# A change to a kernel

A Trainium2 kernel in raw Bass. Each change is traced through the code before it is run; then its result is given, and at the end why.

## The inputs

From the reference program:

~~~python
D_MODEL = 1024
BATCH = 1
SEQ = 1024
DEPTH = 2
GRID_W = 64
CTX_LEN = 256
HEAD_DIM = 64
EPS = 1e-6
NEG_INF = -1e30
A_HEADS = 8
A_KV_HEADS = 2
A_GROUP = A_HEADS // A_KV_HEADS
A_WINDOW = 128
A_BLOCK = 128
A_WIDTH = A_HEADS * HEAD_DIM
A_KV_WIDTH = A_KV_HEADS * HEAD_DIM
ROPE_BASE = 10000.0
B_GROUPS = 4
B_WIDTH = B_GROUPS * HEAD_DIM
CONV_W = 3
R_HEADS = 4
R_WIDTH = R_HEADS * HEAD_DIM
R_CHUNK = 128
F_GROUPS = 4
F_WIDTH = F_GROUPS * HEAD_DIM
N_BRANCH = 4
IN_NAMES = ("a_q", "a_k", "a_v", "a_z", "b_u", "b_b", "b_c", "b_z", "r_q", "r_k", "r_v", "r_z", "f_u", "f_z", "merge")
IN_SIZES = (A_WIDTH, A_KV_WIDTH, A_KV_WIDTH, A_WIDTH, B_WIDTH, B_WIDTH, B_WIDTH, B_WIDTH,
            R_WIDTH, R_WIDTH, R_WIDTH, R_WIDTH, F_WIDTH, F_WIDTH, N_BRANCH * D_MODEL)
IN_WIDTH = sum(IN_SIZES)
CTX_KV_NAMES = ("a_k", "a_v", "r_k", "r_v")
kernel_name = "hybrid_gated_branch_diffusion_trunk"
_drawn_inputs = setup_inputs
def setup_inputs(seed: int = 0) -> dict:
    key = jax.random.key(seed)
    ks = jax.random.split(key, 18)
    f32 = jnp.float32
    def nrm(k, shape, scale):
        return jax.random.normal(k, shape, f32) * scale
    decay_base = jnp.log(2.0 ** (5.0 + jnp.arange(R_HEADS, dtype=f32)) - 1.0)
    return {
        "x": nrm(ks[0], (BATCH, SEQ, D_MODEL), 1.0),
        "c": nrm(ks[1], (BATCH, D_MODEL), 1.0),
        "ctx": nrm(ks[2], (BATCH, CTX_LEN, D_MODEL), 1.0),
        "c_ctx": nrm(ks[3], (D_MODEL,), 1.0),
        "w_ada": nrm(ks[4], (DEPTH, D_MODEL, 3 * D_MODEL), 0.5 * D_MODEL ** -0.5),
        "b_ada": nrm(ks[5], (DEPTH, 3 * D_MODEL), 0.02),
        "norm_pre": 1.0 + nrm(ks[6], (DEPTH, D_MODEL), 0.05),
        "norm_post": 1.0 + nrm(ks[7], (DEPTH, D_MODEL), 0.05),
        "w_in": nrm(ks[8], (DEPTH, D_MODEL, IN_WIDTH), D_MODEL ** -0.5),
        "attn_sink": nrm(ks[9], (DEPTH, A_HEADS), 0.5),
        "conv_w": nrm(ks[10], (DEPTH, CONV_W, B_WIDTH), CONV_W ** -0.5),
        "conv_b": nrm(ks[11], (DEPTH, B_WIDTH), 0.02),
        "ret_decay": decay_base + nrm(ks[12], (DEPTH, 2, R_HEADS), 0.1),
        "w_o_attn": nrm(ks[13], (DEPTH, A_WIDTH, D_MODEL), A_WIDTH ** -0.5),
        "w_o_conv": nrm(ks[14], (DEPTH, B_WIDTH, D_MODEL), B_WIDTH ** -0.5),
        "w_o_ret": nrm(ks[15], (DEPTH, R_WIDTH, D_MODEL), R_WIDTH ** -0.5),
        "w_o_fourier": nrm(ks[16], (DEPTH, F_WIDTH, D_MODEL), F_WIDTH ** -0.5),
        "w_out": nrm(ks[17], (DEPTH, D_MODEL, D_MODEL), D_MODEL ** -0.5),
    }
def setup_inputs(seed=0):
    import zlib
    import numpy as np
    out = dict(_drawn_inputs(seed))
    spreads = {}
    factors = {'norm_post': 2.73, 'attn_sink': 8.0, 'conv_b': 8.0}
    for name, (base, spread) in spreads.items():
        noise = np.random.default_rng([zlib.crc32(name.encode()), seed]).standard_normal(out[name].shape)
        drawn = base * np.exp(spread * noise) if base else spread * noise
        out[name] = __import__('jax').numpy.asarray(drawn.astype(out[name].dtype))
    for name, factor in factors.items():
        out[name] = (out[name] * factor).astype(out[name].dtype)
    return out
~~~

## The kernel

This version passes the check below. Parts that the changes do not touch are left out, as marked.

~~~python
from contextlib import ExitStack
import concourse.bass as bass
from concourse import mybir
import numpy as np
F32 = mybir.dt.float32
F32R = mybir.dt.float32r
BF16 = mybir.dt.bfloat16
ALU = mybir.AluOpType
ACT = mybir.ActivationFunctionType
AX = mybir.AxisListType
P = 128
D = 1024
KT = D // P
SEQ = 1024
CTX = 256
DEPTH = 2
GRID_W = 64
HD = 64
# ... lines 19 to 21 left out
RH = 4
# ... lines 23 to 26 left out
LOOK = 3
ADA_COLS = 3 * D // UNIT
STAGED = 4
SBUF_START = 16512
A_Q, A_K, A_V, A_Z, B_U, B_B, B_C, B_Z, R_Q, R_K, R_V, R_Z, F_U, F_Z, MERGE = (
    0, 4, 5, 6, 10, 12, 14, 16, 18, 20, 22, 24, 26, 28, 30)
Z_A, Z_B, Z_R, Z_F, ZT = 0, 4, 6, 8, 10
FILL = (R_Z, R_Z + 1, F_Z, F_Z + 1)
# ... lines 35 to 37 left out
        self.layer, self.ctx, self.full = layer, ctx, full
# ... lines 39 to 42 left out
        self.NT = self.T // P
# ... lines 44 to 47 left out
        self.opens = ctx and layer == 0
        self.done = 0 if ctx else 1
class Count:
    def __init__(self, eng):
        self.eng, self.n, self.i, self.per = eng, {}, None, {}
    def now(self, name, more=0):
        v = self.n.get(name, 0) + more
        if self.i is not None and self.per.get(name):
            return self.i * self.per[name] + v
        return v
    def take(self, name, by=1):
        self.n[name] = self.n.get(name, 0) + by
        return self.now(name)
    def up(self, name, by=1):
        self.n[name] = self.n.get(name, 0) + by
        return by
    def skip(self, name, by):
        self.n[name] = self.n.get(name, 0) + by
    def loop(self, times, body, **per):
        before = dict(self.n)
# ... lines 68 to 75 left out
def tables():
# ... lines 77 to 108 left out
    small = np.concatenate([np.ones((P, 2), np.float32), (P - 1 - i).astype(np.float32), i.astype(np.float32)], 1)
    out["small"] = small
    return out
def trunk(nc, a, out):
    with ExitStack() as ctx:
        def at(name, shape, offset, dt=F32):
            words = int(np.prod(shape[1:])) * (1 if dt != BF16 else 0.5)
            assert SBUF_START + 4 * (offset + words) <= 229368, name
            return nc.alloc_sbuf_tensor_at(name, shape, dt, offset=SBUF_START + 4 * offset)
        hT = [at("hT_hi", [P, KT, SEQ], 0, F32R), at("hT_lo", [P, KT, SEQ], 8192, F32R)]
        Z = 16384
# ... lines 120 to 124 left out
        W = RAW + 6144
# ... lines 126 to 134 left out
        ident = const("ident", [P, P])
# ... lines 136 to 140 left out
        small = const("small", [P, 4])
        cT = const("cT", [P, 2, KT])
        sT = const("silu_cT", [P, 2, KT])
# ... lines 144 to 147 left out
        lg = const("log_gamma", [P, 2 * RH])
# ... lines 149 to 153 left out
        stat = const("token_stats", [P, 3, 8])
        n_stat = const("norm_stats", [P, 3, 8])
        soft = const("softmax_stats", [P, 4, 4])
# ... lines 157 to 167 stand in the diff
        n_sum = at("ada_sum", [P, 2, 3 * KT], Z + 4192)
        n_bias = at("ada_biasT", [P, 3 * KT], Z + 4240)
        n_post = at("norm_postT", [P, KT], Z + 4264)
        n_gate = at("ada_gateT", [P, 2, KT], Z + 4272)
        n_gate_row = at("ada_gate_row", [P, P], Z + 4288)
        x_keep = at("x_tile_kept", [P, 4, D], Z)
        c_late = at("c_tile_late", [P, 2, D], W + 8192)
# ... lines 175 to 181 stand in the diff
        q_next = at("a_q_split_next", [P, 2, SEQ], W + 15368, F32R)
        q_last = [at(f"a_q_split_last{n}", [P, 512], place, F32R) for n, place in enumerate(
            (Z + 3584, Z + 4096, Z + 4608, Z + 9728))]
        rope_a = at("rope_a", [P, 2, SEQ], W + 13312)
        kx = at("a_kT", [P, 2, 2, SEQ], W + 4096, F32R)
# ... lines 187 to 237 left out
        sq_junk = at("square_junk", [P, 512], Z + 3072)
        sq_junk_late = at("square_junk_late", [P, 512], Z + 4608)
        tmp_blk = [at(f"merge_tmp{b}", [P, 4, 512], Z + b * ZT * 512) for b in range(2)]
        gp_blk = [at(f"gate_row{b}", [P, D], Z + b * ZT * 512 + 2048) for b in range(2)]
        assert Const.top - 0 <= 53210, Const.top
        ps = ctx.enter_context(nc.psum_tensor("ps", [P, 8, 512], F32))
        x_mid = nc.dram_tensor("x_mid", (SEQ, D), F32, kind="Internal").ap()
        c_mid = nc.dram_tensor("c_mid", (CTX, D), F32, kind="Internal").ap()
        gate_rows = nc.dram_tensor("gate_rows", (DEPTH, 2, D), F32, kind="Internal").ap()
        names = (
# ... lines 248 to 254 stand in the diff
            "score", "sink_col", "max", "prob", "one_over", "over_wide", "over_turned", "over_saved", "weighed", "pv",
            "pT_turned0", "pT_turned1", "pT_turned2", "pT_high0", "pT_high1", "pT_high2", "pT_low0", "pT_low1", "pT_low2",
            "a_split_high", "a_split", "v_high", "q_sum", "q_high", "out_low", "out_sum", "gated",
            "ret_exp", "scanned", "ret_qx", "k_turned", "kz", "inc", "inc_saved", "sT", "sc", "ret_y", "ret_y_saved",
# ... lines 259 to 264 left out
        sem = {n: ctx.enter_context(nc.semaphore(n)) for n in names}
        landed = [ctx.enter_context(nc.semaphore(f"w_landed{r}")) for r in range(HEAD_RING)]
        x_in = [ctx.enter_context(nc.semaphore(f"x_in{t}")) for t in range(SEQ // P)]
        ada_in = [ctx.enter_context(nc.semaphore(f"w_ada_in{k}")) for k in range(KT)]
# ... lines 269 to 281 left out
        for layer in range(DEPTH):
# ... lines 283 to 346 left out
        def token_tile(p, t):
            if p.late:
                return c_late[:, t, :]
            if p.kept:
                return x_keep[:, t, :] if t < p.TB else x_post[:, 2 * (t - p.TB):2 * (t - p.TB) + 2, :].rearrange("p h n -> p (h n)")
            if p.ctx or t < p.TB:
                return x_tile[:, t, :] if p.ctx else x_first[:, t, :]
            return x_spare[t - p.TB][:, :, 256:512]
# ... lines 355 to 375 left out
        def _(eng):
# ... lines 377 to 379 left out
            def free_from(u):
# ... lines 381 to 383 left out
                elif u < HEAD_RING and u >= RING:
                    eng.wait_ge(sem["mod_cols"], 1)
                elif u >= HEAD_RING:
                    eng.wait_ge(sem["w_split"], lows + RING - HEAD_RING)
            def load(source, shape=None):
                src = source() if callable(source) else source
# ... lines 390 to 397 left out
                if r < RING:
                    eng.dma_start(dst, src).then_inc(landed[r], tally.up(f"w_landed{r}", 16))
                    return
                for half in range(2):
                    if shape == k4:
                        part, place = src[:, 2 * half:2 * half + 2, :], dst[:, half, :].rearrange("p (k n) -> p k n", n=P)
                    else:
                        part, place = src[:, half, :] if shape else src[:, half * 256:(half + 1) * 256], dst[:, half, :]
                    eng.dma_start(place, part).then_inc(landed[r], tally.up(f"w_landed{r}", 16))
# ... lines 407 to 413 left out
            def cols(w, k0, col, kk=4):
                at_ = slice(col, col + P) if isinstance(col, int) else bass.ds(eng.snap(col), P)
                return w[k0 * P:(k0 + kk) * P, at_].rearrange("(k p) n -> p k n", p=P)
            def tiles(l, first, count):
                w = a["w_in"][l]
                def body(i):
                    for t in range(2):
# ... lines 421 to 433 stand in the diff
                        load(a["dft_c"][:, n * P:(n + 1) * P, :].rearrange("c p n -> p c n"), {"c": 2, "n": 256})
                    return
                for odd in range(2):
# ... lines 437 to 439 left out
            def merge(p, b):
                l = p.layer
# ... lines 442 to 451 left out
                def stage(n):
                    col, k = n // KT, n % KT
                    eng.wait_ge(sem["ada_free"], n + 1)
                    eng.dma_start(n_stage[n % STAGED][:, :], a["w_ada"][l + 1][k * P:(k + 1) * P, col * UNIT:(col + 1) * UNIT]).then_inc(
# ... lines 456 to 464 left out
            for p in passes:
                l = p.layer
                if not p.full:
# ... lines 468 to 476 stand in the diff
                fourier(p)
                for b in range(p.NB):
                    merge(p, b)
        @block.gpsimd
        def _(eng):
# ... lines 482 to 510 left out
            def attention(p):
                pairs, turned_before = p.NT * 4, tally.now("over_turned")
# ... lines 513 to 555 left out
            first = 0
# ... lines 557 to 568 left out
        def _(eng):
# ... lines 570 to 574 left out
            def mm(dst, lhsT, rhs, start, stop):
                return eng.matmul(dst, lhsT, rhs, start=start, stop=stop)
# ... lines 577 to 580 left out
            def three(dst, a_hi, a_lo, b_hi, b_lo, start, stop):
                mm(dst, a_hi, b_hi, start, False)
                mm(dst, a_hi, b_lo, False, False)
                return mm(dst, a_lo, b_hi, False, stop)
            def modulation(l):
# ... lines 586 to 599 stand in the diff
                eng.wait_ge(sem["hT_pre"], tally.take("hT_pre"))
                for t in range(p.TB):
                    last = eng.transpose(ps[:, bank, t * P:(t + 1) * P],
                                         token_cols(p, b * p.TB + t, k), ident[:, :])
                last.then_inc(sem["turned"], tally.up("turned"))
# ... lines 605 to 610 stand in the diff
                    eng.wait_ge(sem[name], tally.now(name))
                slots = []
                for n in range(4):
# ... lines 614 to 617 left out
                    for k in range(4):
                        w = slice(k * P, (k + 1) * P)
# ... lines 620 to 685 left out
            def turn_values(p, t, before):
# ... lines 687 to 689 left out
                src = buf[raw_no[p.n, t] % 2]
# ... lines 691 to 694 left out
            def attention(p):
# ... lines 696 to 722 left out
                pairs, probs = len(steps) // 2, tally.now("prob")
                def turn_over(g):
# ... lines 725 to 729 left out
                    eng.transpose(ps[:, 6, 2 * P:3 * P], over_cols[p.s][:, g % 2, :], ident[:, :]).then_inc(
# ... lines 731 to 744 left out
                def values(g, c):
# ... lines 746 to 756 left out
                    for j in range(2 * c, 2 * c + chunk(p, qb, c)):
                        v = vx[:, lo + j, kv, :, :] if j < hi - lo else vc[:, j - (hi - lo), kv, :, :]
                        mm(dst, v, pT_hi[:, j, heads_of(g), :], j == 0, False)
                        last = mm(dst, v, pT_lo[:, j, heads_of(g), :], False, j == count - 1)
# ... lines 761 to 763 left out
                for g in range(pairs + 3):
                    if g < pairs:
                        scores(2 * g)
# ... lines 767 to 774 stand in the diff
                        turn_over(g - 2)
                    if 0 < g <= pairs:
                        turn(g - 1, 2)
                        turn(g - 1, 0)
                        turn(g - 1, 1)
            def late_keys(after, p):
                eng.wait_ge(sem["raw_free"], 2 + raw_no[after.n, A_V] + 1)
                for i, n in enumerate(outside_in(p)):
                    for j in range(2):
                        last = eng.transpose(ps[:, 4 + i, j * P:(j + 1) * P], rk_late[:, j, n * P:(n + 1) * P], ident[:, :])
# ... lines 785 to 793 left out
            def ret_scores(p, i):
# ... lines 795 to 799 left out
                last.then_inc(sem["sT"], tally.up("sT"))
# ... lines 801 to 872 left out
            def latent_fourier(p):
                for j in range(2):
                    eng.wait_ge(sem["folded"], tally.take("folded"))
                    for x in range(p.heads):
                        side, rows = x // 2, slice(x % 2 * P, (x % 2 + 1) * P)
                        for c in range(2):
                            cols = slice(j * 256 + c * P, j * 256 + (c + 1) * P)
# ... lines 880 to 967 left out
                            eng.wait_ge(sem["hT_pre"], tally.now("hT_pre", 4))
# ... lines 969 to 993 left out
            for p in passes:
# ... lines 995 to 1006 left out
                if p.ctx:
                    norm(p)
                    pe_goes_on(eng, tally)
                    eng.wait_ge(sem["hT_pre"], tally.now("hT_pre", 4))
# ... lines 1011 to 1021 left out
                    project(p, 4)
                stage_end(eng, tally, "pe")
# ... lines 1024 to 1029 stand in the diff
                fill = filler(p)
                fill_in(fill, 2 * p.NB)
                turn_values(p, R_V, A_V)
# ... lines 1033 to 1047 left out
        def _(eng):
# ... lines 1049 to 1058 left out
            def act(dst, src, func=ACT.Copy, **kw):
                return eng.activation(dst, src, func, **kw)
            def split_high(count):
                for _ in range(count):
                    if split[0] >= total_units:
                        return
                    u, r = split[0], split[0] % RING
                    split[0] += 1
                    eng.wait_ge(landed[raw_slot(u)], tally.take(f"w_landed{raw_slot(u)}", 16 if raw_slot(u) < RING else 32))
# ... lines 1068 to 1080 stand in the diff
                eng.dma_start(sink[:, :], a["attn_sink"][l:l + 1, :].partition_broadcast(P).rearrange("p a n -> p (a n)")).then_inc(sem["small_in"], tally.up("small_in", 16))
                eng.dma_start(decay[:, :], a["ret_decay"][l:l + 1].rearrange("a d h -> a (d h)").partition_broadcast(P)
                     .rearrange("p a n -> p (a n)")).then_inc(sem["small_in"], tally.up("small_in", 16))
            def log_gamma(step):
                if step == 0:
                    eng.wait_ge(sem["log_one"], tally.take("log_one"))
                    act(lt[:, 1, :], lt[:, 0, :], ACT.Exp, scale=-1.0).then_inc(sem["log_exp"], tally.up("log_exp"))
                elif step == 1:
                    eng.wait_ge(sem["log_one"], tally.take("log_one"))
                    act(lt[:, 3, :], lt[:, 2, :], ACT.Ln).then_inc(sem["log_ln"], tally.up("log_ln"))
                else:
                    eng.wait_ge(sem["log_gamma"], tally.take("log_gamma"))
                    for d in range(2):
                        act(zeta[:, d, :], lg[:, d * RH:(d + 1) * RH], ACT.Exp, scale=small[:, 2 + d:3 + d]).then_inc(sem["act_own"], tally.up("act_own"))
# ... lines 1095 to 1111 stand in the diff
                eng.dma_start(dst, src if len(dst.shape) == 2 else src.rearrange("p (a n) -> p a n", n=256)).then_inc(
                    x_in[t], tally.up(f"x_in{t}", 16))
            def tokens(p, b):
                for t in range(b * p.TB, (b + 1) * p.TB):
                    load_tokens(p, t)
            def square(p, t):
                eng.wait_ge(x_in[t], tally.now(f"x_in{t}"))
                if tally.now("square"):
                    eng.wait_ge(sem["square"], tally.now("square"))
                junk = n_sq_late[:, :, :] if p.layer else n_sq[:, :, 256:512] if p.ctx else n_sq_first[:, :, :]
# ... lines 1122 to 1128 left out
            def squares(p, b):
                for t in range(b * p.TB, (b + 1) * p.TB):
                    square(p, t)
                root(p, b)
            def high(p, b, k):
                eng.wait_ge(sem["hT_pre"], tally.take("hT_pre"))
# ... lines 1135 to 1139 left out
            def evacuate(p, t, dst, func=ACT.Copy, **kw):
# ... lines 1141 to 1150 left out
                first = 6 + tile_no[p.n, t] % 2 if p.late else fill_bank(p, t) if t in FILL else 2 * (tile_no[p.n, t] % 2)
                act(dst, banks(first, p), func, **kw).then_inc(sem["proj_out"], tally.up("proj_out"))
            def queries_high(p, t):
                src = buf[raw_no[p.n, A_Q + t] % 2]
# ... lines 1155 to 1163 left out
                            last.then_inc(sem["act_own"], tally.up("act_own"))
# ... lines 1165 to 1184 left out
                eng.activation(kc[:, :, 0, :], kd_c[:, :, :], ACT.Copy).then_inc(sem["act_own"], tally.up("act_own"))
# ... lines 1186 to 1191 left out
            def attention(p):
# ... lines 1193 to 1227 left out
                pairs = len(steps) // 2
# ... lines 1229 to 1246 left out
                    act(xi[:, h, :], r_tab[:, 4, :], ACT.Exp, scale=lgd[:, h:h + 1]).then_inc(sem["act_own"], tally.up("act_own"))
                for h in range(RH):
                    act(r_e[:, h, 0, :], r_tab[:, 0, :], ACT.Exp, scale=lg[:, h:h + 1]).then_inc(sem["act_own"], tally.up("act_own"))
                    act(r_e[:, h, 1, :], r_tab[:, 2, :], ACT.Exp, scale=lg[:, RH + h:RH + h + 1]).then_inc(sem["ret_exp"], tally.up("ret_exp"))
            def states(p):
                if p.full:
                    tile_range(p, FILL[0], FILL[0] + 1)
                into, first = ret_store(p)[3], 6 if p.late else 2
# ... lines 1255 to 1264 left out
                def squares(i):
                    eng.wait_ge(sem["ret_mean"], tally.take("ret_mean"))
                    for h in range(RH):
                        if tally.now("ret_square"):
                            eng.wait_ge(sem["ret_square"], tally.now("ret_square"))
                        act(r_sq[:, :], r_y[:, order[i], h, :], ACT.Square,
                            accum_out=r_stat[:, 3, order[i] * RH + h:order[i] * RH + h + 1]).then_inc(
                                sem["ret_square"], tally.up("ret_square"))
# ... lines 1273 to 1278 left out
                            sem["act_own"], tally.up("act_own"))
# ... lines 1280 to 1312 left out
                eng.wait_ge(sem["gate_out"], tally.now("gate_out"))
# ... lines 1314 to 1408 left out
                        sem["gate_out"], tally.up("gate_out", 16))
# ... lines 1410 to 1424 left out
                    act(stat[:, 2, 0:p.TB], stat[:, 1, 4:4 + p.TB], ACT.Sqrt).then_inc(sem["act_own"], tally.up("act_own"))
                    eng.wait_ge(sem["act_own"], tally.now("act_own"))
# ... lines 1427 to 1456 left out
            for p in passes:
# ... lines 1458 to 1484 left out
                sink_column(p, 0)
                if p.kept:
                    states(passes[p.n - 1])
# ... lines 1488 to 1493 stand in the diff
                decay_tables()
                tile_range(p, B_B, R_Q)
# ... lines 1496 to 1517 left out
        def _(eng):
            tally = Count(eng)
            eng.sem_inc(sem["hT_pre"], tally.up("hT_pre", 4))
# ... lines 1521 to 1528 left out
            def tt(dst, x, y, op=ALU.mult):
                return eng.tensor_tensor(dst, x, y, op)
            def constants():
                eng.wait_ge(sem["const_in"], tally.take("const_in", 48))
                eng.tensor_copy(ident_r[:, :], ident[:, :]).then_inc(sem["dve_own"], tally.up("dve_own"))
                eng.tensor_copy(mask_r[:, :, :], m_mask[:, :, :]).then_inc(sem["dve_own"], tally.up("dve_own"))
                eng.wait_ge(sem["dve_own"], tally.now("dve_own"))
            def log_gamma(step):
                if step:
                    log_gamma_next(step)
                    return
                eng.tensor_scalar(lt[:, 1, :], decay[:, :], -1.0, None, ALU.mult).then_inc(sem["dve_own"], tally.up("dve_own"))
                eng.wait_ge(sem["dve_own"], tally.now("dve_own"))
                tt(lt[:, 0, :], decay[:, :], lt[:, 1, :], ALU.max).then_inc(sem["log_one"], tally.up("log_one"))
            def log_gamma_next(step):
                if step == 3:
                    eng.wait_ge(sem["zeta_exp"], tally.take("zeta_exp"))
                    eng.tensor_scalar(zeta[:, :, :], zeta[:, :, :], SCALE, None, ALU.mult).then_inc(sem["dve_own"], tally.up("dve_own"))
# ... lines 1547 to 1550 left out
                eng.wait_ge(sem["log_exp"], tally.take("log_exp"))
                eng.tensor_scalar(lt[:, 2, :], lt[:, 1, :], 1.0, None, ALU.add).then_inc(sem["log_one"], tally.up("log_one"))
                eng.wait_ge(sem["log_one"], tally.now("log_one"))
                eng.tensor_scalar(lt[:, 4, :], lt[:, 2, :], -1.0, None, ALU.add).then_inc(sem["dve_own"], tally.up("dve_own"))
                eng.wait_ge(sem["dve_own"], tally.now("dve_own"))
                tt(lt[:, 4, :], lt[:, 1, :], lt[:, 4, :], ALU.subtract).then_inc(sem["dve_own"], tally.up("dve_own"))
                eng.wait_ge(sem["dve_own"], tally.now("dve_own"))
                eng.reciprocal(lt[:, 5, :], lt[:, 2, :]).then_inc(sem["dve_own"], tally.up("dve_own"))
                eng.wait_ge(sem["dve_own"], tally.now("dve_own"))
                tt(lt[:, 4, :], lt[:, 4, :], lt[:, 5, :]).then_inc(sem["dve_own"], tally.up("dve_own"))
                eng.wait_ge(sem["dve_own"], tally.now("dve_own"))
            def log_gamma_last():
                eng.wait_ge(sem["log_ln"], tally.take("log_ln"))
                tt(lt[:, 4, :], lt[:, 4, :], lt[:, 3, :], ALU.add).then_inc(sem["dve_own"], tally.up("dve_own"))
                eng.wait_ge(sem["dve_own"], tally.now("dve_own"))
                eng.tensor_scalar(lt[:, 5, :], decay[:, :], 0.0, None, ALU.min).then_inc(sem["dve_own"], tally.up("dve_own"))
                eng.wait_ge(sem["dve_own"], tally.now("dve_own"))
                tt(lg[:, :], lt[:, 5, :], lt[:, 4, :], ALU.subtract).then_inc(sem["dve_own"], tally.up("dve_own"))
                eng.wait_ge(sem["dve_own"], tally.now("dve_own"))
                eng.tensor_copy(lgd[0:HD, :], lg[0:HD, 0:RH]).then_inc(sem["dve_own"], tally.up("dve_own"))
                eng.wait_ge(sem["dve_own"], tally.now("dve_own"))
                eng.tensor_copy(lgd[HD:P, :], lg[HD:P, RH:2 * RH]).then_inc(sem["log_gamma"], tally.up("log_gamma"))
            def next_modulation():
                cols = n_cols[:, :, :, :].rearrange("p n c r -> p (n c) r")
                for s in range(2):
                    tt(n_sum[:, s, :], cols[:, :, s], n_bias[:, :], ALU.add).then_inc(sem["dve_own"], tally.up("dve_own"))
                eng.wait_ge(sem["dve_own"], tally.now("dve_own"))
                for s in range(2):
                    ins = tt(n_gate[:, s, :], n_sum[:, s, 2 * KT:3 * KT], n_post[:, :])
                    ins.then_inc(sem["gate_cols"], tally.up("gate_cols")) if s else ins.then_inc(sem["dve_own"], tally.up("dve_own"))
                for s in range(2):
                    eng.tensor_copy(mod[:, s, 1, :], n_sum[:, s, 0:KT]).then_inc(sem["dve_own"], tally.up("dve_own"))
                    eng.scalar_tensor_tensor(mod[:, s, 0, :], n_sum[:, s, KT:2 * KT], 1.0, gpre[:, :],
# ... lines 1584 to 1606 stand in the diff
                eng.tensor_scalar(n_stat[:, 1, at_], n_stat[:, 0, at_], 1.0 / D, EPS, ALU.mult, ALU.add).then_inc(sem["mean"], tally.up("mean"))
            def one_over_root(p, b):
                at_ = slice(b * p.TB, (b + 1) * p.TB)
                eng.wait_ge(sem["root"], tally.take("root"))
                eng.reciprocal(n_stat[:, 0, at_], n_stat[:, 2, at_]).then_inc(sem["dve_own"], tally.up("dve_own"))
                eng.wait_ge(sem["dve_own"], tally.now("dve_own"))
            def scale_tile(p, t):
                eng.tensor_scalar(token_tile(p, t), token_tile(p, t), n_stat[:, 0, t:t + 1], None, ALU.mult).then_inc(sem["normed"], tally.up("normed"))
            def scaled(p, b):
                mean(p, b)
                one_over_root(p, b)
                if p.kept:
                    eng.wait_ge(sem["x_out"], 16 * (passes[0].NT + p.NT))
                for t in range(b * p.TB, (b + 1) * p.TB):
                    scale_tile(p, t)
            def shift(p, b, k, bank):
# ... lines 1623 to 1625 left out
                eng.tensor_scalar(n_tmp[:, k % 4, 0:p.BW], ps[:, bank, 0:p.BW], mod[:, p.s, 0, k:k + 1],
                                  mod[:, p.s, 1, k:k + 1], ALU.mult, ALU.add).then_inc(sem["hT_pre"], tally.up("hT_pre"))
            def low_part(p, b, k):
                c = slice(p.h0 + b * p.BW, p.h0 + (b + 1) * p.BW)
                eng.wait_ge(sem["hT_high"], tally.take("hT_high"))
                ins = tt(hT[1][:, k, c], n_tmp[:, k % 4, 0:p.BW], hT[0][:, k, c].bitcast(F32), ALU.subtract)
                name = "hT_low_odd" if k % 2 else "hT_low"
                ins.then_inc(sem[name], tally.up(name))
# ... lines 1634 to 1646 left out
                                               mod[:, p.s, 1, k:k + 1], ALU.mult, ALU.add).then_inc(sem["hT_pre"], tally.up("hT_pre"))
# ... lines 1648 to 1654 left out
            def to(p, t, outs, last=True):
                src = buf[raw_no[p.n, t] % 2]
# ... lines 1657 to 1659 left out
                    eng.stream_shuffle(turned[:, 0:p.T], src[:, 0:p.T], [(i + 16) % 32 for i in range(32)]).then_inc(sem["dve_own"], tally.up("dve_own"))
                    eng.wait_ge(sem["dve_own"], tally.now("dve_own"))
                    table = rope_a if t <= A_K else rope
                    tt(src[:, 0:p.T], src[:, 0:p.T], table[:, 0, :]).then_inc(sem["dve_own"], tally.up("dve_own"))
                    tt(turned[:, 0:p.T], turned[:, 0:p.T], table[:, 1, :]).then_inc(sem["dve_own"], tally.up("dve_own"))
                    eng.wait_ge(sem["dve_own"], tally.now("dve_own"))
                for n, (dst, row, rows) in enumerate(outs):
                    x = src[row:row + rows, 0:p.T]
                    ins = eng.tensor_copy(dst, x) if p.ctx else tt(dst, x, turned[row:row + rows, 0:p.T], ALU.add)
                    ins.then_inc(sem["raw_free"], tally.up("raw_free")) if last and n == len(outs) - 1 else ins.then_inc(sem["dve_own"], tally.up("dve_own"))
            def split_queries(p, t):
                src = buf[raw_no[p.n, A_Q + t] % 2]
# ... lines 1672 to 1675 left out
                for hh in range(2):
                    rows, other = slice(hh * HD, hh * HD + HD), slice(HD - hh * HD, P - hh * HD)
                    for dst, n0, n in queries(2 * t + hh, p.T):
                        ins = tt(dst[other, :], src[rows, n0:n0 + n], dst[rows, :].bitcast(F32), ALU.subtract)
# ... lines 1680 to 1684 left out
                    eng.tensor_copy(dst[:, 0:4, :], ps[:, 4, :].rearrange("p (n d) -> p n d", d=P)).then_inc(sem["dve_own"], tally.up("dve_own"))
# ... lines 1686 to 1690 left out
            def a_keys(p):
# ... lines 1692 to 1697 left out
                eng.wait_ge(sem["dve_own"], tally.now("dve_own"))
                for which in range(2):
                    outs = halves(kx[:, 0, which, :], kx[:, 1, which, :])
                    for n, (dst, row, rows) in enumerate(outs):
                        src = key[row:row + rows, :]
                        if which == 0:
                            ins = eng.tensor_copy(dst, src)
                        else:
                            high = kx[row:row + rows, row // HD, 0, :]
                            ins = tt(dst, src, high.bitcast(F32), ALU.subtract)
                        name = "raw_free" if which and n == len(outs) - 1 else "dve_own"
                        ins.then_inc(sem[name], tally.up(name))
                    eng.wait_ge(sem["dve_own"], tally.now("dve_own"))
# ... lines 1711 to 1735 left out
                    sem["dve_own"], tally.up("dve_own"))
                tt(vc[:, :, :, 1, :], v_c[:, :, :].rearrange("p t (k d) -> p t k d", k=2),
                   vc[:, :, :, 0, :].bitcast(F32), ALU.subtract).then_inc(sem["a_split"], tally.up("a_split"))
            def attention(p):
# ... lines 1740 to 1764 left out
                def add_halves(g):
# ... lines 1766 to 1768 left out
                    for half in range(2):
                        rows = slice(half * HD, half * HD + HD)
                        ins = tt(o_sum[rows, g % 2, :, :], ps[0:HD, 7, :].rearrange("p (h n) -> p h n", h=4)[:, half::2, :],
                                 o_low[:, half::2, :], ALU.add)
                        ins.then_inc(sem["out_sum"], tally.up("out_sum")) if half else ins.then_inc(
                            sem["dve_own"], tally.up("dve_own"))
                if p.ctx:
                    context_low()
                pairs, groups = len(steps) // 2, len(steps) // 4
                for g in range(pairs + 3):
                    if 1 < g <= pairs + 1:
                        low(g - 2, 2)
                    if g < pairs:
                        maximum(2 * g)
                    if 1 < g <= pairs + 1:
                        low(g - 2, 0)
                    if 0 < g <= pairs:
                        one_over(g - 1)
                    if 1 < g <= pairs + 1:
                        low(g - 2, 1)
                    if g < pairs:
# ... lines 1790 to 1795 stand in the diff
                eng.wait_ge(sem["gated"], tally.now("gated"))
            def convolution(p):
                for j in range(2):
                    src = buf[raw_no[p.n, B_C + j] % 2]
                    placed(p, B_C + j)
                    eng.memset(c_cu[:, j, 1:2], 0.0).then_inc(sem["dve_own"], tally.up("dve_own"))
                    eng.memset(c_cu[:, j, 2 + p.T:3 + p.T], 0.0).then_inc(sem["dve_own"], tally.up("dve_own"))
                    tt(c_cu[:, j, 2:2 + p.T], src[:, 0:p.T], c_u[:, j, 0:p.T]).then_inc(sem["raw_free"], tally.up("raw_free"))
                    eng.wait_ge(sem["raw_free"], tally.now("raw_free"))
                    eng.wait_ge(sem["dve_own"], tally.now("dve_own"))
                    y, u = c_y[:, j, 0:p.T], c_cu[:, j, :]
                    eng.tensor_scalar(y, u[:, 1:1 + p.T], convw[:, j, 0:1], convw[:, j, 3:4], ALU.mult, ALU.add).then_inc(sem["dve_own"], tally.up("dve_own"))
                    eng.wait_ge(sem["dve_own"], tally.now("dve_own"))
                    eng.scalar_tensor_tensor(y, u[:, 2:2 + p.T], convw[:, j, 1:2], y, ALU.mult, ALU.add).then_inc(sem["dve_own"], tally.up("dve_own"))
                    eng.wait_ge(sem["dve_own"], tally.now("dve_own"))
                    eng.scalar_tensor_tensor(y, u[:, 3:3 + p.T], convw[:, j, 2:3], y, ALU.mult, ALU.add).then_inc(sem["dve_own"], tally.up("dve_own"))
                    eng.wait_ge(sem["dve_own"], tally.now("dve_own"))
                    tt(y, y, c_b[:, j, 0:p.T]).then_inc(sem["dve_own"], tally.up("dve_own"))
                    eng.wait_ge(sem["dve_own"], tally.now("dve_own"))
# ... lines 1815 to 1818 left out
            def decay_tables():
# ... lines 1820 to 1824 left out
                tt(dt_[:, :, :], r_e[:, :, 0, :], r_e[:, :, 1, :], ALU.add).then_inc(sem["dve_own"], tally.up("dve_own"))
            def decayed(p, i):
                eng.wait_ge(sem["sT"], tally.take("sT"))
                if i > 1:
                    eng.wait_ge(sem["ret_y"], tally.take("ret_y"))
                for h in range(2):
                    ins = tt(r_sc[:, i % 2, h::2, :],
                             ps[:, h, 0:2 * P].rearrange("p (j n) -> p j n", j=2), dt_[:, h::2, :])
                    ins.then_inc(sem["sc"], tally.up("sc")) if h else ins.then_inc(sem["dve_own"], tally.up("dve_own"))
# ... lines 1834 to 1842 left out
            def states(p):
# ... lines 1844 to 1852 left out
                for i in range(p.NT):
                    eng.wait_ge(sem["k_turned"], tally.take("k_turned"))
                    k = ps[:, i % 2 + (4 if p.late else 0), 0:RH * HD].rearrange("p (h d) -> p h d", h=RH)
                    for d in range(2):
                        ins = tt(r_kz[:, i % 2, :, d, :], k, zeta[:, d, :].unsqueeze(2).to_broadcast([P, RH, HD]))
# ... lines 1858 to 1872 left out
            def retention(p):
# ... lines 1874 to 1905 left out
                def fold(j):
                    if not p.ctx:
                        placed(p, F_U + j)
                        first, second = f_u[:, j, 0:512], f_u[:, j, 512:1024]
                        tt(f_fold[:, j, 0, :], first, second, ALU.add).then_inc(sem["dve_own"], tally.up("dve_own"))
                        tt(f_fold[:, j, 1, :], first, second, ALU.subtract).then_inc(sem["dve_own"], tally.up("dve_own"))
                        for side in range(2):
# ... lines 1913 to 1919 left out
                            for c in range(2):
                                ins = tt(f_sides[:, j, side, c, 1:256], ahead, back, ALU.subtract if c != side else ALU.add)
# ... lines 1922 to 2169 left out
~~~

## The check

Each version is built for the chip and then run in the instruction-level simulator with its race detector on. The run must end, and the outputs must be finite and agree with the reference within bounds. A version can fail by a data race, a semaphore race, a deadlock, NaN or inf, wrong values, a read of memory that it has not written, or a refusal by the build. The simulator fills memory that was never written with NaN and refuses most reads of bytes that still belong to an earlier tile.

## Change 1, to the kernel above

~~~diff
--- before.py
+++ after.py
@@ -157,11 +157,15 @@
         rope = at("rope", [P, 2, SEQ], W + 14336)
         buf = [at("proj_raw0", [P, SEQ], W + 10240), at("proj_raw1", [P, SEQ], W + 11264)]
         turned = at("rope_turned", [P, SEQ], W + 12288)
-        w_ada = at("w_ada", [P, KT, 3 * D], 0)
-        m_rows = at("mod_rows", [P, 3 * D], W)
-        m_bias = at("mod_bias", [P, 3 * D], W + 3072)
-        m_gpost = at("mod_gpost", [P, D], W + 6144)
-        m_gate = at("mod_gate", [P, D], W + 7168)
+        w_ada = [at(f"w_ada{k}", [P, 2 * D], place) for k, place in enumerate(
+            (*(Z + 2048 * k for k in range(5)), W + 6144, W + 8192, W + 16384))]
+        w_gate = [at(f"w_ada_gate{n}", [P, KT, SEQ], 8192 * n)[:, :, 0:512] for n in range(2)]
+        m_rows = at("mod_rows", [P, 3, 512], W)
+        m_bias = at("mod_bias", [P, 2 * D], W + 3072)
+        m_part = at("mod_part", [P, 2, 512], W + 5120)
+        g_bias = at("gate_bias", [P, KT, SEQ], 0)[:, 0:4, 512:768]
+        g_post = at("gate_post", [P, KT, SEQ], 0)[:, 4:8, 512:768]
+        m_gate = at("mod_gate", [P, KT, SEQ], 8192)[:, 0:4, 512:768]
         n_stage = [at(f"ada_w{n}", [P, UNIT], Z + 1536 + 512 * n) for n in range(STAGED)]
         n_part = [at(f"ada_part{s}", [P, 4, P], place) for s, place in enumerate((Z + 3584, Z + 4448))]
         n_cols = at("ada_cols", [P, ADA_COLS, 4, 2], Z + 4096)
@@ -175,7 +179,7 @@
         n_sq_late = at("norm_square_late", [P, 4, 256], Z + 8192)
         x_first = at("x_tile_first", [P, 4, D], Z + 4096)
         x_tile = at("x_tile", [P, 4, D], W + 10240)
-        m_mask = at("mask_f32", [P, 2, P], W + 10240)
+        m_mask = at("mask_f32", [P, 2, P], W + 12288)
         n_sq = at("norm_square", [P, 4, 512], W + 14336)
         n_tmp = at("norm_tmp", [P, 4, 512], Z + 8192)
         q_first = at("a_q_split", [P, 4, SEQ], W, F32R)
@@ -248,7 +252,7 @@
             "act_own", "dve_own",
             "w_high", "w_split", "w_slot", "w_used",
             "const_in", "c_in", "small_in", "gate_out", "x_out", "rope_in", "ret_in", "head_in", "post_in",
-            "silu_c", "mod_rows", "mod_saved", "mod_cols", "gate_made", "log_exp", "log_one", "log_ln",
+            "silu_c", "mod_rows", "mod_saved", "mod_cols", "scale_sum", "scale_copied", "gate_rows", "gate_made", "gate_in", "w_gate_in", "log_exp", "log_one", "log_ln",
             "log_gamma", "zeta_exp",
             "square", "mean", "root", "normed", "turned", "hT_pre", "hT_high", "hT_low", "hT_low_odd",
             "proj_out", "raw_free", "v_turned",
@@ -421,13 +425,24 @@
                         for u in range(2):
                             load(cols(w, 4 * u, i * (2 * P) + (first + t) * P), k4)
                 rounds(count // 2, body, 4)
-            def ada(layer, k):
-                if k > 1:
-                    eng.wait_ge(ada_in[k - 2], 16)
-                eng.dma_start(w_ada[:, k, :], a["w_ada"][layer][k * P:(k + 1) * P, :]).then_inc(ada_in[k], 16)
+            def constants():
+                eng.dma_start(cT[:, :, :], a["c_cols"]).then_inc(sem["c_in"], tally.up("c_in", 16))
+                eng.dma_start(ident[:, :], a["ident"]).then_inc(sem["const_in"], tally.up("const_in", 16))
+                eng.dma_start(small[:, :], a["small"]).then_inc(sem["const_in"], tally.up("const_in", 16))
+                eng.dma_start(m_mask[:, :, :], a["mask"]).then_inc(sem["const_in"], tally.up("const_in", 16))
             def modulation(p):
                 for k in range(KT):
-                    ada(p.layer, k)
+                    if k > 1:
+                        eng.wait_ge(ada_in[k - 2], 16)
+                    eng.dma_start(w_ada[k][:, :], a["w_ada"][p.layer][k * P:(k + 1) * P, 0:2 * D]).then_inc(ada_in[k], 16)
+                    if k == 2:
+                        for t in range(p.NT):
+                            eng.dma_start(token_tile(p, t), a["ctx"][0][t * P:(t + 1) * P, :]).then_inc(x_in[t], 16)
+            def gate_slices(p):
+                for k in range(KT):
+                    for n in range(2):
+                        eng.dma_start(w_gate[n][:, k, :], a["w_ada"][p.layer][k * P:(k + 1) * P, 2 * D + n * 512:2 * D + (n + 1) * 512]).then_inc(
+                            sem["w_gate_in"], tally.up("w_gate_in", 16))
             def fourier(p):
                 if p.ctx:
                     for n in range(2):
@@ -468,9 +483,12 @@
                     tiles(l, A_K, 2)
                     tiles(l, R_K, 4)
                     continue
+                if p.ctx:
+                    constants()
+                    modulation(p)
                 tiles(l, A_Q, 2)
                 if p.ctx:
-                    modulation(p)
+                    gate_slices(p)
                 tiles(l, A_Q + 2, F_U - 2)
                 tiles(l, F_Z, 2)
                 tiles(l, F_U, 2)
@@ -586,14 +604,27 @@
                 eng.wait_ge(sem["silu_c"], tally.take("silu_c"))
                 for k in range(KT):
                     eng.wait_ge(ada_in[k], 16)
-                    for n in range(6):
-                        ins = mm(ps[0:2, n, :], sT[:, :, k], w_ada[:, k, n * 512:(n + 1) * 512], k == 0, k == KT - 1)
+                    for n in range(3):
+                        ins = mm(ps[0:2, n, :], sT[:, :, k], w_ada[k][:, n * 512:(n + 1) * 512], k == 0, k == KT - 1)
                         if k == KT - 1:
                             ins.then_inc(sem["mod_rows"], tally.up("mod_rows"))
-                eng.wait_ge(sem["mod_saved"], tally.take("mod_saved", 6))
-                for c in range(2 * KT):
-                    last = eng.transpose(ps[:, 6, 2 * c:2 * c + 2], m_rows[0:2, c * P:(c + 1) * P], ident[0:2, 0:2])
+                eng.wait_ge(sem["scale_copied"], tally.take("scale_copied"))
+                for c in range(4):
+                    for s in range(2):
+                        col, w = 2 * (12 + c) + s, slice(c * P, (c + 1) * P)
+                        mm(ps[:, 3, col:col + 1], m_part[:, s, w], small[:, 0:1], True, False)
+                        mm(ps[:, 3, col:col + 1], m_bias[0:1, 3 * 512 + c * P:3 * 512 + (c + 1) * P], small[0:1, 0:1], False, True)
+                eng.wait_ge(sem["mod_saved"], tally.take("mod_saved", 3))
+                for c in range(12):
+                    last = eng.transpose(ps[:, 3, 2 * c:2 * c + 2], m_rows[0:2, c // 4, c % 4 * P:(c % 4 + 1) * P], ident[0:2, 0:2])
                 last.then_inc(sem["mod_cols"], tally.up("mod_cols"))
+            def gate_products(i):
+                if i == 0:
+                    eng.wait_ge(sem["w_gate_in"], tally.take("w_gate_in", 16 * 2 * KT))
+                k, n = i // 2, i % 2
+                last = mm(ps[0:2, 2 * n, :], sT[:, :, k], w_gate[n][:, k, :], k == 0, k == KT - 1)
+                if k == KT - 1:
+                    last.then_inc(sem["gate_rows"], tally.up("gate_rows"))
             def turn_tokens(p, b, k, bank):
                 if k == 0:
                     eng.wait_ge(sem["normed"], tally.take("normed", p.TB))
@@ -605,6 +636,8 @@
             def norm(p):
                 for b in range(p.done, p.NB):
                     for k in range(KT):
+                        if p.opens and k == 3:
+                            eng.wait_ge(sem["hT_pre"], tally.now("hT_pre", 2))
                         turn_tokens(p, b, k, k % 4)
             def first_tiles(p):
                 for name in () if p.kept else ("hT_low", "hT_low_odd"):
@@ -767,8 +800,12 @@
                     if g > 2:
                         values(g - 3, 0)
                         values(g - 3, 1)
+                    if p.opens and g < KT:
+                        gate_products(2 * g)
                     if g < pairs:
                         scores(2 * g + 1)
+                    if p.opens and g < KT:
+                        gate_products(2 * g + 1)
                     if g > 2:
                         values(g - 3, 2)
                     if 1 < g <= pairs + 1:
@@ -1024,6 +1061,8 @@
                 attention(p)
                 pe_goes_on(eng, tally)
                 eng.wait_ge(sem["prob"], tally.take("prob", 2))
+                if p.opens:
+                    eng.wait_ge(sem["gate_made"], tally.take("gate_made"))
                 project(p, 8)
                 pe_goes_on(eng, tally)
                 project(p, 6)
@@ -1068,13 +1107,10 @@
                     eng.wait_ge(sem["w_used"], tally.take("w_used"))
                     act(split_like(w_hi[:, r, :], u), raw_unit(u)).then_inc(sem["w_high"], tally.up("w_high"))
             def constants():
-                eng.dma_start(cT[:, :, :], a["c_cols"]).then_inc(sem["c_in"], tally.up("c_in", 16))
-                eng.dma_start(ident[:, :], a["ident"]).then_inc(sem["const_in"], tally.up("const_in", 16))
-                eng.dma_start(m_mask[:, :, :], a["mask"]).then_inc(sem["const_in"], tally.up("const_in", 16))
-                eng.dma_start(small[:, :], a["small"]).then_inc(sem["const_in"], tally.up("const_in", 16))
-                eng.wait_ge(sem["c_in"], tally.now("c_in"))
+                small_tables(0)
+                eng.dma_start(m_bias[0:2, :], a["b_ada"][0:1, 0:2 * D].partition_broadcast(2).rearrange("p a n -> p (a n)")).then_inc(sem["small_in"], tally.up("small_in", 16))
+                eng.wait_ge(sem["c_in"], tally.take("c_in", 16))
                 act(sT[:, :, :], cT[:, :, :], ACT.Silu).then_inc(sem["silu_c"], tally.up("silu_c"))
-                split_high(LOOK)
             def small_tables(l):
                 eng.dma_start(gpre[:, :], a["norm_pre_cols"][l]).then_inc(sem["small_in"], tally.up("small_in", 16))
                 eng.dma_start(convw[:, :, :], a["conv_cols"][l]).then_inc(sem["small_in"], tally.up("small_in", 16))
@@ -1095,17 +1131,24 @@
                     act(gch[:, :], lgd[:, :], ACT.Exp, scale=float(P)).then_inc(sem["zeta_exp"], tally.up("zeta_exp"))
             def modulation(p):
                 l = p.layer
-                small_tables(l)
-                eng.dma_start(m_bias[0:2, :], a["b_ada"][l:l + 1, :].partition_broadcast(2).rearrange("p a n -> p (a n)")).then_inc(sem["small_in"], tally.up("small_in", 16))
-                eng.dma_start(m_gpost[0:2, :], a["norm_post"][l:l + 1, :].partition_broadcast(2).rearrange("p a n -> p (a n)")).then_inc(sem["small_in"], tally.up("small_in", 16))
-                eng.wait_ge(sem["small_in"], tally.now("small_in"))
+                for t in range(p.NT):
+                    tally.skip(f"x_in{t}", 16)
+                squares(p, 0)
                 for step in range(3):
                     log_gamma(step)
-                tokens(p, 0)
-                squares(p, 0)
+                eng.wait_ge(sem["scale_sum"], tally.take("scale_sum"))
+                for s in range(2):
+                    if s:
+                        eng.wait_ge(sem["scale_sum"], tally.take("scale_sum"))
+                    act(m_part[:, s, :], ps[:, 4 + s, :]).then_inc(sem["act_own" if s == 0 else "scale_copied"],
+                                                                   tally.up("act_own" if s == 0 else "scale_copied"))
+                split_high(LOOK)
+                for row, src in ((g_bias, a["b_ada"][l:l + 1, 2 * D:3 * D]), (g_post, a["norm_post"][l:l + 1, :])):
+                    eng.dma_start(row[0:2, :, :], src.partition_broadcast(2).rearrange("p a (c n) -> p (a c) n", n=256)).then_inc(
+                        sem["gate_in"], tally.up("gate_in", 16))
+            def save_gate(l):
                 eng.wait_ge(sem["gate_made"], tally.take("gate_made"))
-                eng.dma_start(gate_rows[l], m_gate[0:2, :]).then_inc(sem["gate_out"], tally.up("gate_out", 16))
-                eng.wait_ge(sem["gate_out"], tally.now("gate_out"))
+                eng.dma_start(gate_rows[l].rearrange("s (c n) -> s c n", n=256), m_gate[0:2, :, :]).then_inc(sem["gate_out"], tally.up("gate_out", 16))
             def load_tokens(p, t):
                 src = ((a["ctx"][0] if p.ctx else a["x"][0]) if p.layer == 0 else (c_mid if p.ctx else x_mid))[t * P:(t + 1) * P, :]
                 dst = token_tile(p, t)
@@ -1488,6 +1531,8 @@
                 tile_range(p, B_U - 1, B_U)
                 stage_end(eng, tally, "act")
                 attention(p)
+                if p.opens:
+                    save_gate(p.layer)
                 stage_end(eng, tally, "act")
                 eng.dma_start(r_tab[:, :, :], a["ret"]).then_inc(sem["ret_in"], tally.up("ret_in", 16))
                 tile_range(p, B_U, B_B)
@@ -1584,23 +1629,45 @@
                                                   ALU.add, ALU.mult).then_inc(sem["dve_own"], tally.up("dve_own"))
             def modulation(p):
                 eng.wait_ge(sem["silu_c"], tally.take("silu_c"))
-                eng.wait_ge(sem["small_in"], tally.take("small_in", 16 * 6))
-                for step in range(4):
+                scale_sums(0, 3)
+                eng.wait_ge(sem["small_in"], tally.take("small_in", 16 * 5))
+                for step in range(2):
                     log_gamma(step)
+                scale_sums(3, 4)
+                log_gamma(2)
                 scaled(p, 0)
-                for n in range(6):
+                scale_sums(4, 5)
+                log_gamma(3)
+                scale_sums(5, KT)
+                for n in range(3):
                     eng.wait_ge(sem["mod_rows"], tally.take("mod_rows"))
-                    c = slice(n * 512, (n + 1) * 512)
-                    tt(m_rows[0:2, c], ps[0:2, n, :], m_bias[0:2, c], ALU.add).then_inc(sem["mod_saved"], tally.up("mod_saved"))
-                eng.wait_ge(sem["mod_saved"], tally.now("mod_saved"))
-                tt(m_gate[0:2, :], m_rows[0:2, 2 * D:3 * D], m_gpost[0:2, :]).then_inc(sem["gate_made"], tally.up("gate_made"))
+                    tt(m_rows[0:2, n, :], ps[0:2, n, :], m_bias[0:2, n * 512:(n + 1) * 512], ALU.add).then_inc(sem["mod_saved"], tally.up("mod_saved"))
                 eng.wait_ge(sem["mod_cols"], tally.take("mod_cols"))
-                cols = ps[:, 6, 0:4 * KT].rearrange("p (k s) -> p k s", s=2)
+                cols = ps[:, 3, 0:4 * KT].rearrange("p (k s) -> p k s", s=2)
                 for s in range(2):
                     eng.tensor_copy(mod[:, s, 1, :], cols[:, 0:KT, s]).then_inc(sem["dve_own"], tally.up("dve_own"))
                     eng.scalar_tensor_tensor(mod[:, s, 0, :], cols[:, KT:2 * KT, s], 1.0, gpre[:, :],
                                                   ALU.add, ALU.mult).then_inc(sem["dve_own"], tally.up("dve_own"))
                 eng.wait_ge(sem["dve_own"], tally.now("dve_own"))
+            def scale_sums(first, last):
+                for k in range(first, last):
+                    eng.wait_ge(ada_in[k], 16)
+                    for s in range(2):
+                        w, name = w_ada[k][:, 3 * 512:4 * 512], "scale_sum" if k == KT - 1 else "dve_own"
+                        if k == 0:
+                            ins = eng.tensor_scalar(ps[:, 4 + s, :], w, sT[:, s, 0:1], None, ALU.mult)
+                        else:
+                            ins = eng.scalar_tensor_tensor(ps[:, 4 + s, :], w, sT[:, s, k:k + 1], ps[:, 4 + s, :], ALU.mult, ALU.add)
+                        ins.then_inc(sem[name], tally.up(name))
+                    eng.wait_ge(sem["dve_own"], tally.now("dve_own"))
+            def gate_row_products():
+                eng.wait_ge(sem["gate_in"], tally.take("gate_in", 32))
+                eng.wait_ge(sem["gate_rows"], tally.take("gate_rows", 2))
+                for n in range(2):
+                    tt(m_gate[0:2, 2 * n:2 * n + 2, :], ps[0:2, 2 * n, :].rearrange("p (c m) -> p c m", m=256),
+                       g_bias[0:2, 2 * n:2 * n + 2, :], ALU.add).then_inc(sem["dve_own"], tally.up("dve_own"))
+                eng.wait_ge(sem["dve_own"], tally.now("dve_own"))
+                tt(m_gate[0:2, :, :], m_gate[0:2, :, :], g_post[0:2, :, :]).then_inc(sem["gate_made"], tally.up("gate_made"))
             def mean(p, b):
                 at_ = slice(b * p.TB, (b + 1) * p.TB)
                 eng.wait_ge(sem["square"], tally.take("square", p.TB))
@@ -1790,6 +1857,8 @@
                         maximum(2 * g + 1)
                     if g > 2 and g % 2 == 0:
                         add_halves((g - 3) // 2)
+                    if p.opens and g == pairs:
+                        gate_row_products()
                 tally.skip("over_wide", pairs)
                 tally.skip("over_saved", pairs)
                 tally.skip("gated", groups)
~~~

### Trace

1. Hunks in order.
 - Allocation: `w_ada` becomes eight [P, 2048] tiles in the Z and W regions. `w_gate`, `g_bias`, `g_post` and `m_gate` become views of the hT space. `m_rows` is [P, 3, 512], and `m_part` is new at W+5120.
 - `m_mask` moves to W+12288.
 - New semaphores: `scale_sum`, `scale_copied`, `gate_rows`, `gate_in`, `w_gate_in`.
 - Sync queue: takes over the constants, the ada tiles (2048 columns), the ctx tokens and the gate slices.
 - PE: `modulation` uses banks 0 to 2 for products and bank 3 for columns. `gate_products` writes banks 0 and 2 inside `attention`. `norm` gets a wait on `hT_pre`, and a `gate_made` wait precedes `project(p, 8)`.
 - ACT: `constants` issues the small tables. `modulation` is reordered with `squares(p, 0)` first, then `log_gamma`, then the `scale_sum` copies. `save_gate` runs after attention.
 - DVE: `modulation` interleaves `scale_sums` with the `log_gamma` steps and `scaled`. `gate_row_products` runs at g == pairs.

2. Space. ctx has two token tiles, so `x_tile[:, 0:2]` covers W+10240 to W+12288. The moved `m_mask` takes W+12288 to W+12544, just past them. `m_rows` ends at W+1536, `m_bias` spans W+3072 to W+5120, `m_part` ends at W+6144, and `w_ada[5]` starts there. `w_ada[6]` ends at W+10240, where the tokens start. The ctx square junk lies in W+14336 to W+16384, and `w_ada[7]` starts at W+16384. These are disjoint. `w_ada[7]` against the constants rests on lines left out.

3. Is the new count on `small_in` right? DVE takes `16 * 5`. ACT issues gpre, convw, sink and decay, then `m_bias`, which makes 5 DMAs and 80. `const_in` gets three DMAs, 48, matching `tally.take("const_in", 48)`. `x_in[t]` is incremented on the sync queue, and ACT's `tally.skip(f"x_in{t}", 16)` makes `square` wait for 16. The counts agree.

4. Bank 3 and the column order. PE fills columns 24 to 31 with pairs of matmuls. The first has start True and the second adds on the same column at once, so the bank-wide clearing of bits by a later pair hurts no finished sum. Transposes then fill columns 0 to 23. Columns 2*(12+c)+s for c = 0..3 reach 24 to 31, which matches `ps[:, 3, 0:4 * KT]`, 32 columns. `small[:, 0:1]` is ones. DVE reads only after `mod_cols`. Values come out right.

5. Banks 4 and 5: DVE accumulates there with one PSUM tensor input, one SBUF tensor and one pointer scalar. The Trainium skill's page "PSUM — Partial Sum Buffer" allows one PSUM tensor input to VectorE and asks for 4-byte writes; both hold. At k = 7, s = 0 and s = 1 each raise `scale_sum`; ACT waits 1 for bank 4 and 2 for bank 5, so DVE and ACT never share a bank.

6. Order of waits between ACT and DVE in `modulation`. Removed ACT order: `log_gamma(step)` for 0 to 2, `tokens`, `squares(p, 0)`. New ACT order: `squares(p, 0)`, then `for step in range(3): log_gamma(step)`. The question is whether `squares` can finish before any `log_gamma` step has run on ACT.
 - `squares` calls `square(p, t)` for t = 0, 1 and then `root(p, b)`. So `root` is inside the call, ahead of `log_gamma(0)`.
 - The Sqrt of `root` reads `n_stat[:, 1, at_]`. Its only printed writer is DVE's `mean`, which ends `.then_inc(sem["mean"], ...)`. In turn `one_over_root` waits on `sem["root"]` and reads `n_stat[:, 2, at_]`. The body of `root` is among the lines left out, but its input is made by `mean`, and the `mean` semaphore is raised for that reader.
 - DVE reaches `mean` only in `scaled(p, 0)`, after `scale_sums(0, 3)`, `small_in`, `log_gamma(0)`, `log_gamma(1)`, `scale_sums(3, 4)` and `log_gamma(2)`.

7. DVE by hand. `log_gamma(0)` writes `lt[:, 0, :]` and raises `log_one` to 1, without any wait on ACT. `log_gamma(1)` goes to `log_gamma_next(1)`, which skips the step 3 branch and meets `eng.wait_ge(sem["log_exp"], tally.take("log_exp"))`, value 1. The few lines between are left out; the chain Exp, +1, Ln fixes step 1 as the one that consumes `log_exp`. Nothing in it can raise `log_exp`, since the only printed increment is ACT's `log_gamma(0)`: `act(lt[:, 1, :], lt[:, 0, :], ACT.Exp, scale=-1.0).then_inc(sem["log_exp"], ...)`.

8. Closing the loop. ACT sits in `root(p, 0)` waiting for `mean` = 1, with `log_gamma(0)` behind it in its own stream. DVE sits in `log_gamma(1)` waiting for `log_exp` = 1, with `scaled` and its `mean` behind it. Each needs an instruction that follows the other's blocked wait. Could another engine raise either? PE's modulation raises `mod_rows` and `mod_cols` only, and the sync queue raises neither `mean` nor `log_exp`. No printed line breaks the cycle.

9. Does the removed order explain the earlier pass? There, ACT ran steps 0 to 2 and DVE ran steps 0 to 3, paired, before either touched squares and mean. DVE then ran `mean` while ACT stood in `root`. The new DVE order still puts steps 1 and 2 before `scaled`, while ACT now puts `root` first, so the pairing is inverted.

10. Remaining places, briefly. `gate_products` runs i = 0 to 15 over eight pairs (two tiles, four pairs each), and `gate_rows` reaches 2, as DVE takes. `w_gate_in` totals 256 for 16 DMAs, as PE takes. Whether banks 0 and 2 are idle in ctx attention, and where the head-ring slots lie against `g_bias` and `m_gate`, is in lines left out. These come later than the stall.

11. Weighing: the ACT/DVE cycle comes at the start of the first pass, holds on any schedule, and precedes every gate access. One unseen part is the wait in `root`; without it the Sqrt would read statistics not yet written, which would fail otherwise. The forecast is a deadlock, with ACT on `mean` and DVE on `log_exp`.

Verdict before the run: it deadlocks (chance of passing: 4 in 100).

### Result

The version deadlocked.

~~~text
DeadlockException: Deadlock detected!
simulate(): machine quiescent with 68 timeline(s) still parked — deadlock:
  core 0 I-14113: parked on SemWait { wait: SyncWait { sync_type: semaphore, id: 131, ant_name: Some("mean"), wait_mode: sem_ge_imm, wait_value: Some(1), wait_reg: None }, receive_overhead_ns: 8 }
  core 0 I-1698: parked on SemWait { wait: SyncWait { sync_type: semaphore, id: 102, ant_name: Some("w_high"), wait_mode: sem_ge_imm, wait_value: Some(1), wait_reg: None }, receive_overhead_ns: 35 }
[cut]
~~~

## Trying a fix

Steps 6 to 8 found this: I-14113, parked on `mean` at 1, is likely ACT's `root`. The `w_high` wait at 1 (I-1698) starves because `split_high(LOOK)` follows. The message is cut before any `log_exp` line. ACT must run its `log_gamma` steps before `squares(p, 0)`, matching DVE's kept order.

~~~diff
--- before.py
+++ after.py
@@ -1134,7 +1134,7 @@
                 for t in range(p.NT):
                     tally.skip(f"x_in{t}", 16)
-                squares(p, 0)
                 for step in range(3):
                     log_gamma(step)
+                squares(p, 0)
                 eng.wait_ge(sem["scale_sum"], tally.take("scale_sum"))
                 for s in range(2):
~~~

ACT now answers DVE's steps 0, 1 and 2 before it enters `root`; DVE then reaches `mean`, and `zeta_exp` is already raised for step 3. No count or address changes. The token loads stay on the sync queue. The remaining risk is a second fault hidden by the early stall: the gate views in hT space, banks 0 and 2 during attention, or the later `split_high`. Their printed counts agree, so a pass is likely. Chance of passing: 86 in 100.

The patched version passed the check.

The run confirms that ordering ACT's `log_gamma` steps ahead of `squares(p, 0)` ends the stall; the patched version was not run on a chip. The patch cures the fault and gives up the early start of the squares. "ACT must run its `log_gamma` steps before `squares(p, 0)`" is too strong: DVE's `scaled(p, 0)` could instead move ahead of `log_gamma(1)`. That the parked wait is in `root` was a guess at left-out lines.

## Why change 1 failed

The rule comes from the code: ACT and DVE each take their waits in program order, and crossed waits never end. The kernel that passed before ran the `log_gamma` steps ahead of squares on ACT and ahead of `scaled` on DVE, so the orders agreed. The Trainium skill's page on debugging hangs names unsatisfiable semaphore waits as a usual cause. These two waits cannot be met on any schedule, so a chip would be expected to hang too (not run).

The trace in hindsight. Steps 6 to 8 decided it. The message shows an unmet wait on `mean`, which fits ACT's half, though it does not name the engine; DVE's half rests on the code and on the patched version, which changes nothing but ACT's order.

Step 9 overstates "before either touched squares and mean": in the old kernel DVE's step 3 waits for `zeta_exp`, and ACT could go on to squares meanwhile. Each engine ran its own steps first. Step 1's "takes over" is wrong for the ada tiles and the gate slices: the removed `ada`, in the same function, already loaded all those columns.

Step 11's "precedes every gate access" is not shown: `gate_slices` sits on the sync queue with no wait of its own printed.

The counts recompute: 5 × 16 = 80, 16 products, 16 × 16 = 256. Steps 6 and 7 rested partly on left-out lines, the body of `root` and the wait's surroundings; the result settles that there is a wait on `mean`. The doubts of step 10 ended with the patched version, within the simulator alone.

To carry over. When a change reorders blocks that exchange semaphores on one engine, list each partner engine's order of the same waits and increments and check that no cycle of waits closes, in which every increment waited for stands behind another wait of the cycle.
